# A change to a kernel

A Trainium2 kernel in raw Bass. Each change is traced through the code before it is run; then its result is given, and at the end why.

## The inputs

From the reference program:

~~~python
D_MODEL = 1024
BATCH = 1
SEQ = 256
DEPTH = 2
FOX_HEADS = 4
FOX_HEAD_DIM = 64
MOBA_HEADS = 4
MOBA_HEAD_DIM = 64
MOBA_BLOCK = 256
MOBA_TOPK = 3
MOBA_Q_CHUNK = 32
MLA_HEADS = 8
MLA_NOPE_DIM = 64
MLA_ROPE_DIM = 32
MLA_V_DIM = 64
MLA_Q_RANK = 256
MLA_KV_RANK = 128
ROPE_THETA = 10000.0
T5_BUCKETS = 32
T5_MAX_DISTANCE = 128
Q_BLOCK = 128
D_FF = -(-8 * D_MODEL // (3 * 256)) * 256
RMS_EPS = 1e-6
FOX_W = FOX_HEADS * FOX_HEAD_DIM
MOBA_W = MOBA_HEADS * MOBA_HEAD_DIM
MLA_W = MLA_HEADS * MLA_V_DIM
MIX_WIDTH = FOX_W + MOBA_W + MLA_W
IN_SIZES = (FOX_W, FOX_W, FOX_W, FOX_HEADS, MOBA_W, MOBA_W, MOBA_W, MLA_Q_RANK, MLA_KV_RANK, MLA_ROPE_DIM)
IN_WIDTH = 3 * FOX_W + FOX_HEADS + 3 * MOBA_W + MLA_Q_RANK + MLA_KV_RANK + MLA_ROPE_DIM
DEPTH_2 = 4
CHUNK = 64
N_MIXERS = 3
NORM_EPS = 1e-6
N_SUBLAYER_NORMS = 6
HG_EXPAND = 128
HG_HEADS = D_MODEL // HG_EXPAND
HG_F_DIM = HG_HEADS * HG_EXPAND
HG_V_DIM = D_MODEL // HG_HEADS
HG_BLOCK = 16
HG_MID = HG_BLOCK // 2
def setup_inputs(seed=0):
    out = dict(first_inputs(seed))
    for name, value in second_inputs(seed + 1).items():
        if name != "x":
            out[name + "_2"] = value
    return out
def setup_inputs(seed=0):
    import zlib
    import numpy as np
    out = dict(_drawn_inputs(seed))
    spreads = {}
    factors = {}
    for name, (base, spread) in spreads.items():
        noise = np.random.default_rng([zlib.crc32(name.encode()), seed]).standard_normal(out[name].shape)
        drawn = base * np.exp(spread * noise) if base else spread * noise
        out[name] = __import__('jax').numpy.asarray(drawn.astype(out[name].dtype))
    for name, factor in factors.items():
        out[name] = (out[name] * factor).astype(out[name].dtype)
    return out
~~~

## The kernel

This version passes the check below. Parts that the changes do not touch are left out, as marked.

~~~python
from contextlib import ExitStack, contextmanager
import numpy as np
import concourse.bass as bass
from concourse import mybir
F32 = mybir.dt.float32
F32R = mybir.dt.float32r
U32 = mybir.dt.uint32
ALU = mybir.AluOpType
ACT = mybir.ActivationFunctionType
AXX = mybir.AxisListType.X
P = 128
S = 256
# ... lines 13 to 99 left out
    def step(self, name, sem=None, by=1):
        sem = sem or self.own
        key = sem.name
        self.count[key] = self.count.get(key, 0) + by
        if name:
            self.table[name] = (sem, self.count[key], tuple(i for i, _, _ in self.loops))
        return by
# ... lines 107 to 110 left out
    def at(self, name, back=0):
        if name not in self.table:
            return 1
        sem, value, where = self.table[name]
        mine = {i: reg for i, reg, _ in self.loops}
        for i in where:
            if i not in mine:
                value += (self.trips[i] - 1) * self.per.get((i, sem.name), 0)
        if back:
            value -= back * self.per.get((self.loops[-1][0], sem.name), 0)
        for i in where:
            if i in mine:
                value = mine[i] * self.per.get((i, sem.name), 0) + value
        return value
    def units(self, value, which, ring=None):
# ... lines 126 to 134 left out
        before, r, n = dict(self.count), self.r, self.n
# ... lines 136 to 145 left out
def program(nc, A, out, table, per, trips):
    ctx = ExitStack()
    with ctx:
# ... lines 149 to 151 left out
        xn = sb("xn", [P, NT, D])
        tmp = sb("tmp", [P, D])
# ... lines 154 to 158 left out
        h_hi, h_lo = (h_both[:, :, i, :] for i in range(2))
# ... lines 160 to 169 left out
        at = [0]
# ... lines 171 to 190 left out
        vector_step, gpsimd_step = sem("vector_step"), sem("gpsimd_step")
# ... lines 192 to 224 left out
        rot = [xn[:, i // 2, 512 + (i % 2) * 256:768 + (i % 2) * 256] for i in range(4)]
# ... lines 226 to 233 left out
        osb = xn
        at[0] = 0
# ... lines 236 to 239 left out
        osq, hd = (tmp[:, i * 512:i * 512 + 512].rearrange("p (a b) -> p a b", a=2) for i in range(2))
# ... lines 241 to 251 left out
        ho = xn
        at[0] = 0
# ... lines 254 to 261 left out
        o_hi = [a_hi[:, 0:2, :]] + [h_hi[:, 2 * u:2 * u + 2, :] for u in range(1, 4)]
        o_lo = [a_lo[:, 0:2, :]] + [h_lo[:, 2 * u:2 * u + 2, :] for u in range(1, 4)]
# ... lines 264 to 266 left out
        do = xn
        at[0] = 0
        band = m([4, S + P])
        pu = m([4, NT, CH])
        def pooled_parts(g):
            if g == POOL_ORDER[0]:
                return a_hi[:, 0:2, :], a_lo[:, 0:2, :]
            return h_hi[:, 2 * g:2 * g + 2, :], h_lo[:, 2 * g:2 * g + 2, :]
        rows_c, ident_c = tmp[:, 0:P], tmp[:, P:P + 8]
        bucket = tmp[:, 3 * P:3 * P + T5_W]
        rows_v, rows_w = (xn[:, 1, i * P:i * P + P] for i in range(2))
# ... lines 278 to 303 left out
        def part_of(p):
            return 2 if unscaled(p) or modulated(p) else 4
        def modulated(p):
            return p in ("F0", "M1", "F1")
# ... lines 308 to 311 left out
        inverse_row = xn[:, 0, 0:S]
        inverse_diagonal = xn[:, 1, 0:S]
        gate_scaled = xn[:, 0, 2 * S:4 * S]
        low_part = xn[:, 1, 2 * S:4 * S]
# ... lines 316 to 449 left out
        def _(pe):
# ... lines 451 to 465 left out
            def stationary(o, name, ready=None, kt=KD, halfway=None):
                hi, lo = unit()
                for c in range(2):
                    if halfway and c:
                        halfway()
                    for k in range(kt):
# ... lines 472 to 474 left out
                        mm = mm3(o[:, c * S:c * S + S], hi[:, s], lo[:, s], h_hi[:, k, :], h_lo[:, k, :],
                                 k == 0, k == kt - 1)
                mm.then_inc(unit_multiplied, st.step(name, unit_multiplied))
            def stationary_wide(banks, name, halfway=None):
                hi, lo = unit()
                for c in range(2):
                    if halfway and c:
                        halfway()
                    for k in range(KD):
                        s = slice(k * CH + c * P, k * CH + c * P + P)
                        pe.matmul(B[banks[c]], hi[:, s], h_both[:, k, :, :].rearrange("p a b -> p (a b)"), start=k == 0, stop=False)
                        mm = pe.matmul(B[banks[c]][:, 0:S], lo[:, s], h_hi[:, k, :], start=False, stop=k == KD - 1)
# ... lines 487 to 559 left out
            def transposes(p, src, t, name="xn"):
                for k in range(KD):
                    n = part_of(p)
                    if name == "xn" and k % 4 == 0:
                        pe.wait_ge(vector_step, st.at(f"{p}.xn{t}.{k // 4}"))
# ... lines 565 to 569 left out
            def first_pair(p, works, turned=False):
                if modulated(p):
                    transposes(p, xn, 0)
# ... lines 573 to 576 left out
                    transposes(p, xn, 1)
# ... lines 578 to 587 left out
                else:
                    units = []
                    if not turned:
                        transposes(p, xn, 0)
                    for i, (work, name) in enumerate(works):
                        units.append(unit())
                        work(units[i], 0, p if i == 0 else None)
                        if i == 0 and not turned:
                            transposes(p, xn, 1)
# ... lines 597 to 599 left out
            def by_tokens(o, n):
                def work(w, t, ready, part=None, ks=range(KD)):
                    hi, lo = w
                    out = o[:, t * n:t * n + n]
                    for k in ks:
# ... lines 605 to 607 left out
                        if part == "rounded":
                            pe.matmul(out, h_hi[:, k, rows_of], hi[:, s], start=k == 0, stop=False)
                            mm = pe.matmul(out, h_lo[:, k, rows_of], hi[:, s], start=False, stop=False)
                        elif part == "rest":
                            mm = pe.matmul(out, h_hi[:, k, rows_of], lo[:, s], start=False, stop=k == KD - 1)
                        else:
                            mm = mm3(out, h_hi[:, k, rows_of], h_lo[:, k, rows_of], hi[:, s], lo[:, s], k == 0, k == KD - 1)
                    return mm
                return work
            def stationary_half(o, w, c, name=None):
                hi, lo = w
                for k in range(KD):
                    s = slice(k * CH + c * P, k * CH + c * P + P)
                    mm = mm3(o[:, c * S:c * S + S], hi[:, s], lo[:, s], h_hi[:, k, :], h_lo[:, k, :], k == 0, k == KD - 1)
                if name:
                    mm.then_inc(unit_multiplied, st.step(name, unit_multiplied))
            def moving_half(o, w, t, name=None):
                hi, lo = w
                for k in range(KD):
                    s = slice(k * CH, k * CH + CH)
                    mm = mm3(o[:, t * CH:t * CH + CH], h_hi[:, k, t * P:t * P + P], h_lo[:, k, t * P:t * P + P],
# ... lines 629 to 631 left out
            def ffn(p, after=lambda c: None):
# ... lines 633 to 664 left out
                for c in range(2):
                    for t in range(NT):
                        mm = pe.transpose(B[6][:, c * S + t * P:c * S + t * P + P],
                                          tmp[:, 2 * S + t * CH + c * P:2 * S + t * CH + c * P + P], ident[:, :])
# ... lines 669 to 688 left out
                into_y_pair(p, (f"{p}.last.down", f"{p}.end.down"), ((a_hi, a_lo), (h_hi, h_lo)), False, True,
                            last_inputs)
            def mixer1(l):
# ... lines 692 to 696 left out
                def at(e):
                    st.r = first + MIX_LOADS[l].index(e)
                first_pair(p, ((by_tokens(B[0], CH), f"{p}.c_q"), (by_tokens(B[1], CH), f"{p}.c_kv")), l == 0)
                at("v_f")
                moving([[(B[2 + t][:, 0:CH + 4], CH + 4)] for t in range(NT)], f"{p}.v_f", CH + 4, h_hi, h_lo, KD, CH + 4)
# ... lines 702 to 794 left out
                def out_unit(w, u, t):
                    return into_y_tile(t, *w, h_hi[:, 2 * u:2 * u + 2, :], h_lo[:, 2 * u:2 * u + 2, :], u == 0, False)
# ... lines 797 to 860 left out
                into_y_pair(p, (f"{p}.out3", f"{p}.out1"), [(h_hi[:, 2 * u:2 * u + 2, :], h_lo[:, 2 * u:2 * u + 2, :]) for u in (3, 1)],
# ... lines 862 to 871 left out
            def hgrn(p):
# ... lines 873 to 876 left out
                def moving_unit(u, e, c, halfway=None):
                    if c:
                        pe.wait_ge(st.sem_of(f"{p}.{e}{c - 1}.ev"), st.at(f"{p}.{e}{c - 1}.ev"))
                    moving([[(B[u][:, t * CH:t * CH + CH], CH)] for t in range(NT)], f"{p}.{e}{c}", CH, h_hi, h_lo, KD, CH, halfway)
                def scores(c):
# ... lines 882 to 889 left out
                    for h in range(2):
                        for t in range(NT):
                            ts = slice(t * P, t * P + P)
                            mm = pe.matmul(B[bi][:, (2 * h + t) * P:(2 * h + t) * P + P], k_r[c % 2][:, h, ts],
                                           q_r[c % 2][:, h, ts], start=True, stop=True)
# ... lines 895 to 912 left out
                def state_product(c):
# ... lines 914 to 916 left out
                    for h in range(2):
                        hh = 2 * c + h
                        mm = pe.matmul(B[bs][:, 2 * P + h * P:2 * P + h * P + P], ksT[:, h, :],
                                       hv[:, 0, hh * P:hh * P + P], start=True, stop=True)
                    mm.then_inc(tensor_step, st.step(f"{p}.s{c}"))
                def outputs(c):
                    bo = 1 if c == 3 else 5
                    pe.wait_ge(vector_step, st.at(f"{p}.atm{c}"))
                    for t in range(NT):
                        if t:
                            pe.wait_ge(vector_step, st.at(f"{p}.S0{c}"))
                        for h in range(2):
                            hh = 2 * c + h
                            o = B[bo][:, (2 * t + h) * P:(2 * t + h) * P + P]
                            mm = pe.matmul(o, atm[:, 2 * h + t, :], hv[:, t, hh * P:hh * P + P], start=True, stop=t == 0)
# ... lines 932 to 945 left out
                def out_pair(u):
# ... lines 947 to 951 left out
                    into_y_pair(p, (f"{p}.out{u}", f"{p}.out{u + 1}"),
                                [(h_hi[:, 2 * v:2 * v + 2, :], h_lo[:, 2 * v:2 * v + 2, :]) for v in (u, u + 1)],
# ... lines 954 to 1070 left out
            def pooling(p):
# ... lines 1072 to 1080 left out
                tokens = lambda u: moving([[(B[u][:, t * CH:t * CH + CH], CH)] for t in range(NT)], f"{p}.p{u}", CH, h_hi, h_lo, KD, CH)
# ... lines 1082 to 1100 left out
                for n in (0, 2):
                    pair = POOL_ORDER[n:n + 2]
                    into_y_pair(p, [f"{p}.out{v}" for v in pair],
                                [(h_hi[:, 2 * v:2 * v + 2, :], h_lo[:, 2 * v:2 * v + 2, :]) for v in pair], n == 0, n == 2,
# ... lines 1105 to 1123 left out
            pe.wait_ge(vector_step, st.at("M0.part.1"))
            bias_rows()
            for t in range(NT):
                pe.wait_ge(scalar_step, st.at(f"M0.xn{t}"))
                for k in range(KD):
                    mm = pe.transpose(B[4 + 2 * t + k // 4][:, (k % 4) * P:(k % 4) * P + P], xn[:, t, k * P:k * P + P], ident[:, :])
# ... lines 1130 to 1168 left out
        def _(act):
# ... lines 1170 to 1176 left out
            def copy(out, in_, scale=1.0):
                return act.activation(out, in_, ACT.Copy, scale=scale)
            def square(name, i, src):
                st.apart()
                act.drain()
                act.activation(junk[:, 0:src.shape[-1]], src, ACT.Square, accum_out=stat[:, 0, i:i + 1]).then_inc(scalar_step, st.step(name))
            def boundary(post, p, prev=None, lead=0):
                if unscaled(p):
                    act.wait_ge(st.sem_of(f"{post}.y0"), st.at(f"{post}.y0"))
                    square(f"{post}.psq0", 4, Yt[:, 0, :])
                    hi(lead)
                    to_h(p, 0)
                    act.wait_ge(st.sem_of(f"{post}.y1"), st.at(f"{post}.y1"))
                    square(f"{post}.psq1", 5, Yt[:, 1, :])
                    act.wait_ge(vector_step, st.at(f"{prev}0.1"))
                    square(f"{p}.sq0", 0, x[:, 0, :])
                    hi(lead)
                    to_h(p, 1)
                    act.wait_ge(vector_step, st.at(f"{prev}1.1"))
                    square(f"{p}.sq1", 1, x[:, 1, :])
                    return
                for t in range(NT):
                    if post:
                        act.wait_ge(st.sem_of(f"{post}.y{t}"), st.at(f"{post}.y{t}"))
                        square(f"{post}.psq{t}", 4 + t, Yt[:, t, :])
                    if lead and t == 0:
                        hi(lead)
                    if p and (t == 0 or not post):
                        act.wait_ge(vector_step, st.at(f"{prev}{t}"))
                        square(f"{p}.sq{t}", t, x[:, t, :])
                if p:
                    to_h(p, 0)
                    if post:
                        act.wait_ge(vector_step, st.at(f"{prev}1"))
                        square(f"{p}.sq1", 1, x[:, 1, :])
                    if p[0] == "F":
                        hi(lead)
                    to_h(p, 1)
            def by_token(out, bank):
                for t in range(NT):
                    mm = act.activation(out[:, t, :], bank[:, t * CH:t * CH + CH], ACT.Identity, scale=stat[:, 2, t:t + 1])
                return mm
            def move_inverse(p, out, bank):
                act.wait_ge(tensor_step, st.at(f"{p}.inverse"))
                copy(out, bank[:, 0:S]).then_inc(scalar_step, st.step(f"{p}.inverse.ev"))
            def to_h(p, t, a=None, b=None):
                a, b = gains(p) if a is None else (a, b)
                n = part_of(p)
                for g in range(KD // n):
                    act.wait_ge(tensor_step, st.at(f"{p}.tr{t}.{g}"))
                    if p == "M0":
                        act.wait_ge(vector_step, st.at(f"M0.ada0.{g}"))
# ... lines 1229 to 1234 stand in the diff
                    for c in range(2):
                        mm = copy(low_part[:, c * S:c * S + S], B[banks[c]][:, S:2 * S])
                    mm.then_inc(scalar_step, st.step(f"{p}.{tag}.{which}_low"))
                def body(tag, prev, before=True):
                    if before:
                        hi(2 * D)
                        hi(KD * CH)
                    act.wait_ge(unit_multiplied, st.at(f"{p}.{tag}.gate"))
                    if folded(p) and before:
                        move_low(p, tag, "gate", GATE_BANKS)
                        act.wait_ge(vector_step, st.at(f"{p}.{tag}.scaled"))
                        act.activation(tmp[:, 0:2 * S], gate_scaled, ACT.Silu).then_inc(scalar_step, st.step(f"{p}.{tag}.silu"))
                    elif folded(p):
                        act.wait_ge(gpsimd_step, st.at(f"{p}.rs"))
                        for t in range(NT):
                            mm = act.activation(tmp[:, t * S:t * S + S], B[0][:, t * S:t * S + S], ACT.Silu, scale=stat[:, 2, t:t + 1])
                        mm.then_inc(scalar_step, st.step(f"{p}.{tag}.silu"))
                    else:
                        act.activation(tmp[:, 0:2 * S], B[0], ACT.Silu).then_inc(scalar_step, st.step(f"{p}.{tag}.silu"))
                    hi(KD * CH)
                    if folded(p) and not before:
                        act.wait_ge(tensor_step, st.at(f"{p}.inverse"))
                        copy(inverse_row, B[2][:, 0:S]).then_inc(scalar_step, st.step(f"{p}.inverse.ev"))
                    if wide(p, tag):
                        act.wait_ge(unit_multiplied, st.at(f"{p}.{tag}.up"))
                        move_low(p, tag, "up", UP_BANKS)
                    act.wait_ge(vector_step, st.at(f"{p}.{tag}.mul"))
                    if before:
                        act.wait_ge(unit_multiplied, st.at(f"{p}.{tag}.down"))
                    else:
                        act.wait_ge(tensor_step, st.at(f"{p}.{tag}.turned"))
                    act.activation(a_hi[:, 0:2, :].rearrange("p a b -> p (a b)"), tmp[:, 2 * S:4 * S] if before else B[6], ACT.Copy)\
                        .then_inc(scalar_step, st.step(f"{p}.{tag}.ahi"))
                body("first", None, False)
                body("second", "first")
                after(1)
                if jobs_of(p):
                    prev = "second"
                    for c, tag in enumerate(chunks_of(p), 2):
                        body(tag, prev)
                        after(c)
                        prev = tag
                else:
                    with st.loop(p, NCH - 3, STEP_UNITS):
                        body("loop", "loop")
                hi(2 * D)
                act.wait_ge(unit_multiplied, st.at(f"{p}.last.gate"))
                if folded(p):
                    act.wait_ge(vector_step, st.at(f"{p}.last.scaled"))
                act.activation(tmp[:, 0:2 * S], gate_scaled if folded(p) else B[0], ACT.Silu).then_inc(scalar_step, st.step(f"{p}.last.silu"))
                hi(2 * D)
                act.wait_ge(vector_step, st.at(f"{p}.last.mul"))
                act.activation(h_hi[:, 0:2, :], shape3(tmp[:, 2 * S:4 * S], 2), ACT.Copy)\
# ... lines 1288 to 1297 left out
            def mixer1(l):
# ... lines 1299 to 1329 left out
                i.then_inc(scalar_step, st.step(f"{p}.latT.hh"))
# ... lines 1331 to 1368 left out
                def group_to_h(kind):
# ... lines 1370 to 1372 left out
                    for k in range(a // P, b // P):
                        i = act.activation(h_hi[:, k, :], B[group_banks(kind)[(k - a // P) // 2]][:, (k % 2) * S:(k % 2) * S + S],
# ... lines 1375 to 1410 left out
            def hgrn(p):
# ... lines 1412 to 1460 left out
                def turned(g):
                    for t in range(NT):
                        act.wait_ge(tensor_step, st.at(f"{p}o.tr{t}.{g}"))
                        for k in range(4 * g, 4 * g + 4):
                            i = act.activation(h_hi[:, k, t * P:t * P + P], B[hgrn_bank(t, g)][:, (k % 4) * P:(k % 4) * P + P],
                                               ACT.Identity, scale=col[:, C_GN + int(p[0]) // 3:C_GN + int(p[0]) // 3 + 1])
                        i.then_inc(scalar_step, st.step(f"{p}o.hh{t}.{g}"))
# ... lines 1468 to 1487 left out
            def diff(p):
# ... lines 1489 to 1507 left out
                def squares(u):
# ... lines 1509 to 1512 left out
                    act.activation(tmp[:, 0:2 * S], B[3], ACT.Square).then_inc(scalar_step, st.step(f"{p}.osq{u}"))
# ... lines 1514 to 1548 left out
            def pooling(p):
# ... lines 1550 to 1570 left out
                for g in POOL_ORDER:
                    act.wait_ge(st.sem_of(f"{p}o.tr{g}"), st.at(f"{p}o.tr{g}"))
                    for k in (2 * g, 2 * g + 1):
                        i = act.activation(h_hi[:, k, :], B[g][:, (k % 2) * S:(k % 2) * S + S], ACT.Identity,
                                           scale=col[:, C_PSCALE + k:C_PSCALE + k + 1])
                    i.then_inc(scalar_step, st.step(f"{p}o.hh{g}"))
# ... lines 1577 to 1590 left out
            for t in range(NT):
                act.wait_ge(gpsimd_step, st.at(f"M0.rs{t}"))
                act.activation(xn[:, t, :], x[:, t, :], ACT.Identity, scale=stat[:, 2, t:t + 1]).then_inc(scalar_step, st.step(f"M0.xn{t}"))
# ... lines 1594 to 1636 left out
        def _(dve):
# ... lines 1638 to 1640 left out
            def lo_part(a, b):
                s = st.n % RING
                return dve.tensor_tensor(w_lo[s][:, a:b], raw[st.r % RING][:, a:b], w_hi[s][:, a:b].bitcast(F32), ALU.subtract)
# ... lines 1644 to 1650 left out
            def lo(n):
                dve.wait_ge(unit_rounded, st.units(st.n + 1, 1))
                s = st.n % RING
                dve.tensor_tensor(w_lo[s][:, 0:n], raw[st.r % RING][:, 0:n], w_hi[s][:, 0:n].bitcast(F32),
                                          ALU.subtract).then_inc(unit_split, st.step("", unit_split))
                st.r += 1
                st.n += 1
            def ts(o, i, a, b, op0=ALU.mult, op1=ALU.add):
                return dve.tensor_scalar(o, i, a, b, op0, op1) if b is not None else \
                    dve.tensor_scalar(o, i, a, None, op0)
# ... lines 1661 to 1664 left out
            def pre(p, t):
                dve.wait_ge(gpsimd_step, st.at(f"{p}.rs{t}"))
                for g in range(2):
                    ts(xn[:, t, g * 512:g * 512 + 512], x[:, t, g * 512:g * 512 + 512], stat[:, 2, t:t + 1], None)\
                        .then_inc(vector_step, st.step(f"{p}.xn{t}.{g}"))
            def boundary(done, p, n=0, factor=1.0, lead=0):
                def post_norm(t):
                    dve.wait_ge(gpsimd_step, st.at(f"{done}.prs{t}"))
                    dve.wait_ge(st.sem_of(f"{done}.post"), st.at(f"{done}.post"))
                    if t:
                        dve.wait_ge(vector_step, st.at(f"{done}.x0"))
                    dve.scalar_tensor_tensor(tmp[:, :], Yt[:, t, :], stat[:, 2, 4 + t:5 + t], post[n][:, :],
                                             ALU.mult, ALU.mult)
                    dve.drain()
                    dve.scalar_tensor_tensor(x[:, t, :], tmp[:, :], factor, x[:, t, :], ALU.mult, ALU.add)\
                        .then_inc(vector_step, st.step(f"{done}.x{t}"))
                def post_norm_halves(t):
                    dve.wait_ge(gpsimd_step, st.at(f"{done}.prs{t}"))
                    dve.wait_ge(st.sem_of(f"{done}.post"), st.at(f"{done}.post"))
                    if t:
                        dve.wait_ge(vector_step, st.at(f"{done}.x0"))
                    for g in range(2):
                        s = slice(g * 512, g * 512 + 512)
                        dve.scalar_tensor_tensor(tmp[:, s], Yt[:, t, s], stat[:, 2, 4 + t:5 + t], post[n][:, s],
                                                 ALU.mult, ALU.mult)
                        dve.drain()
                        dve.scalar_tensor_tensor(x[:, t, s], tmp[:, s], factor, x[:, t, s], ALU.mult, ALU.add)\
                            .then_inc(vector_step, st.step(f"{done}.x{t}.{g}"))
                    st.alias(f"{done}.x{t}", f"{done}.x{t}.1")
                if unscaled(p):
                    post_norm_halves(0)
                    to_h(p, 0)
                    lo_first(p, lead)
                    post_norm_halves(1)
                    to_h(p, 1)
                    lo_second(lead)
                    return
                post_norm(0)
                if modulated(p):
                    lo_first(p, lead)
                    pre(p, 0)
                    post_norm(1)
                    to_h(p, 0)
                    lo_second(lead)
                    pre(p, 1)
                    to_h(p, 1)
                    return
                if p:
                    pre(p, 0)
                post_norm(1)
                if p:
                    dve.wait_ge(vector_step, st.at(f"{done}.x1"))
                    to_h(p, 0)
                    pre(p, 1)
                    lo(lead)
                    to_h(p, 1)
            def to_h(p, t, a=None, b=None):
                a, b = gains(p) if a is None else (a, b)
                for g in range(KD // part_of(p)):
                    to_h_part(p, t, g, a, b)
# ... lines 1725 to 1743 stand in the diff
                    i.then_inc(vector_step, st.step(f"{p}.h{t}.{g}"))
            def ffn(p, lead, after=lambda c: None):
                def jobs(place):
                    for n, (what, i) in enumerate(jobs_of(p).get(place, ()), job_number(p, place, 0) or 0):
                        dve.wait_ge(job_loaded[n % RING], 16 * (n // RING + 1))
                        if n:
                            dve.wait_ge(job_summed, n)
                        v = job_raw[n % RING]
                        if what == "gate":
                            o = acc[:, D:2 * D]
                            dve.scalar_tensor_tensor(o, v[:, 0:D], col[:, C_C + 2 * i:C_C + 2 * i + 1], o, ALU.mult, ALU.add)\
                                .then_inc(vector_step, st.step(f"{p}.even{i}"))
                            dve.wait_ge(vector_step, st.at(f"{p}.even{i}"))
                            dve.scalar_tensor_tensor(o, v[:, D:2 * D], col[:, C_C + 2 * i + 1:C_C + 2 * i + 2], o, ALU.mult, ALU.add)\
                                .then_inc(job_summed, st.step(f"{p}.acc2", job_summed))
                        else:
                            o = acc if what else acc_next
                            if i == 0:
                                dve.wait_ge(bias_loaded, st.at(f"M1.bias{what}"))
                            dve.scalar_tensor_tensor(o, v, col[:, C_C + i:C_C + i + 1], o, ALU.mult, ALU.add)\
                                .then_inc(job_summed, st.step(f"M1.acc{what}", job_summed))
                def join(tag, which, banks):
                    dve.wait_ge(scalar_step, st.at(f"{p}.{tag}.{which}_low"))
                    for c in range(2):
                        s = slice(c * S, c * S + S)
                        i = tt(gate_scaled[:, s], B[banks[c]][:, 0:S], low_part[:, s], ALU.add)
                    i.then_inc(vector_step, st.step(f"{p}.{tag}.{which}_joined"))
                    dve.wait_ge(vector_step, st.at(f"{p}.{tag}.{which}_joined"))
                def scaled(tag):
                    if folded(p):
                        dve.wait_ge(unit_multiplied, st.at(f"{p}.{tag}.gate"))
                        if tag == "second":
                            dve.wait_ge(scalar_step, st.at(f"{p}.inverse.ev"))
                        if wide(p, tag):
                            join(tag, "gate", GATE_BANKS)
                        tt(shape3(gate_scaled, 2), shape3(gate_scaled if wide(p, tag) else B[0], 2),
                           inverse_row.unsqueeze(1).to_broadcast([P, 2, S]), ALU.mult)\
                            .then_inc(vector_step, st.step(f"{p}.{tag}.scaled"))
                def body(tag, prev, before=True, c=0):
                    if before:
                        lo(2 * D)
                        scaled(tag)
                    jobs(f"E{c}")
                    lo(KD * CH)
                    if before:
                        dve.wait_ge(vector_step, st.at(f"{p}.{prev}.act", int(tag == "loop")))
                    dve.wait_ge(scalar_step, st.at(f"{p}.{tag}.silu"))
                    dve.wait_ge(unit_multiplied, st.at(f"{p}.{tag}.up"))
                    if wide(p, tag):
                        join(tag, "up", UP_BANKS)
                    tt(tmp[:, 2 * S:4 * S], tmp[:, 0:2 * S], gate_scaled if wide(p, tag) else B[1], ALU.mult)\
                        .then_inc(vector_step, st.step(f"{p}.{tag}.mul"))
# ... lines 1796 to 1800 left out
                    tt(flat(a_lo[:, 0:2, :]), tmp[:, 2 * S:4 * S] if before else B[6], flat(a_hi[:, 0:2, :].bitcast(F32)), ALU.subtract)\
# ... lines 1802 to 1821 left out
                tt(tmp[:, 2 * S:4 * S], tmp[:, 0:2 * S], B[1], ALU.mult)\
                    .then_inc(vector_step, st.step(f"{p}.last.mul"))
                dve.wait_ge(scalar_step, st.at(f"{p}.last.ahi"))
                tt(h_lo[:, 0:2, :], shape3(tmp[:, 2 * S:4 * S], 2), h_hi[:, 0:2, :].bitcast(F32), ALU.subtract)\
# ... lines 1826 to 1855 left out
            def first_mac(k):
# ... lines 1857 to 1859 left out
                i = dve.scalar_tensor_tensor(acc, v, c, acc, ALU.mult, ALU.add) if k else ts(acc, v, c, None)
# ... lines 1861 to 1876 left out
            def direct_part():
                dve.wait_ge(scalar_step, st.at("L0.col"))
                dve.wait_ge(tensor_step, st.at("M0.direct"))
                tt(col[:, C_PART:C_PART + KD], B[3][:, 0:KD], col[:, C_BIAS:C_BIAS + KD], ALU.add).then_inc(vector_step, st.step("M0.part.0"))
                dve.scalar_tensor_tensor(col[:, C_PART + KD:C_PART + 2 * KD], B[3][:, KD:2 * KD], 1.0,
                                         col[:, C_BIAS + KD:C_BIAS + 2 * KD], ALU.add, ALU.add).then_inc(vector_step, st.step("M0.part.1"))
            def first_half_modulation(g):
                dve.wait_ge(vector_step, st.at("M0.part.1"))
# ... lines 1885 to 1888 left out
                dve.drain()
                tt(col[:, s(C_MIXA)], col[:, s(C_PART + KD)], col[:, s(C_MIX)], ALU.mult).then_inc(vector_step, st.step(f"M0.ada0.{g}"))
            def first_modulation(l):
                dve.wait_ge(scalar_step, st.at(f"L{l}.col"))
                dve.wait_ge(tensor_step, st.at(f"M{l}.cols0"))
                ts(col[:, C_MIXB:C_MIXB + KD], B[3][:, 0:KD], 1.0, None)
# ... lines 1895 to 1902 left out
            def mixer1(l):
                p = f"M{l}"
                first = st.r - 2
                def at(e):
                    st.r = first + MIX_LOADS[l].index(e)
# ... lines 1908 to 1917 left out
                heads = lambda dst, b, name: (
                    ts(dst[0:HD, 0:4:2, :], shape3(b[0:HD, :], 2), 1.0, None),
                    ts(dst[HD:P, 1:4:2, :], shape3(b[HD:P, :], 2), 1.0, None).then_inc(vector_step, st.step(name)))
# ... lines 1921 to 1924 left out
                for t in range(NT):
                    ts(lat[:, t, 0:CH], lat[:, t, 0:CH], stat[:, 2, 2 * t:2 * t + 1], None)
                    ts(lat[:, t, CH:CH + P], lat[:, t, CH:CH + P], stat[:, 2, 2 * t + 1:2 * t + 2], None).then_inc(vector_step, st.step(f"{p}.latn{t}"))
                mac_of(1)
                lo_of("uq")
                dve.wait_ge(scalar_step, st.at(f"{p}.latT.hh"))
                for k in range(3):
                    i = dve.scalar_tensor_tensor(a_lo[:, k, :], B[4 + k // 2][:, (k % 2) * S:(k % 2) * S + S],
                                                 col[:, C_QLAT + k:C_QLAT + k + 1], a_hi[:, k, :].bitcast(F32),
                                                 ALU.mult, ALU.subtract)
# ... lines 1935 to 1939 left out
                ts(qlat[:, 1, :, :].rearrange("p h d -> p (h d)")[:, 0:512], B[3], 1.0, None).then_inc(vector_step, st.step(f"{p}.uq.ev1"))
                lo_of("k_f")
                for c in range(2):
                    dve.wait_ge(unit_multiplied, st.at(f"{p}.ukv{c}"))
                    for t in range(NT):
                        v = B[[(0, 4), (5, 1)][c][t]].rearrange("p (h d) -> p h d", h=4)
                        ts(klat[:, t, 4 * c:4 * c + 4, 0:HD], v[:, :, 0:HD], 1.0, None)
                        ts(vc[:, t, c * CH:c * CH + CH].rearrange("p (h d) -> p h d", h=4), v[:, :, HD:P], 1.0, None).then_inc(vector_step, st.step(f"{p}.ukv{c}.ev"))
# ... lines 1948 to 1965 left out
                def move_keys(g):
                    dve.wait_ge(tensor_step, st.at(f"{p}.ctk{g}"))
                    ts(kcT[0:MLA_QK, 2 * g:2 * g + 2, :], shape3(B[7][0:MLA_QK, :], 2), 1.0, None).then_inc(vector_step, st.step(f"{p}.ck{g}"))
# ... lines 1969 to 1977 left out
                def normed(kind):
                    n, a, b = GROUPS[kind]
                    dve.wait_ge(gpsimd_step, st.at(f"{p}.ors.{kind}"))
                    for t in range(NT):
                        ts(osb[:, t, a:b], osb[:, t, a:b], stat[:, 2, 3 * t + n:3 * t + n + 1], None).then_inc(vector_step, st.step(f"{p}.on.{kind}"))
                def group_to_h(kind):
                    n, a, b = GROUPS[kind]
                    dve.wait_ge(scalar_step, st.at(f"{p}.ohh.{kind}"))
                    for k in range(a // P, b // P):
                        i = dve.scalar_tensor_tensor(h_lo[:, k, :], B[group_banks(kind)[(k - a // P) // 2]][:, (k % 2) * S:(k % 2) * S + S],
                                                     col[:, C_GROUP + k:C_GROUP + k + 1], h_hi[:, k, :].bitcast(F32), ALU.mult, ALU.subtract)
                    i.then_inc(vector_step, st.step(f"{p}.oh.{kind}"))
                for s in range(19):
# ... lines 1991 to 2024 left out
                    elif s == 12:
                        dve.wait_ge(tensor_step, st.at(f"{p}.cols1"))
                        ts(col[:, C_FFNB:C_FFNB + KD], B[4][:, 0:KD], 1.0, None).then_inc(vector_step, st.step(f"{p}.ada1"))
# ... lines 2028 to 2049 left out
            def hgrn(p):
# ... lines 2051 to 2054 left out
                def forget(c):
# ... lines 2056 to 2062 left out
                    for h in range(2):
                        k = 2 * c + h + 8 * layer
                        ts(hf[:, h, :], hf[:, h, :], col[:, C_OML + k:C_OML + k + 1], col[:, C_LBV + k:C_LBV + k + 1]).then_inc(vector_step, st.step(f"{p}.f{c}.{h}"))
                    dve.wait_ge(vector_step, st.at(f"{p}.f{c}.1"))
                    ts(flat(hk), flat(hf), -1.0, 1.0).then_inc(vector_step, st.step(f"{p}.k{c}"))
                    follow()
                def sums_of(c):
# ... lines 2070 to 2076 left out
                    ts(ends[:, :, 1:NHB + 1], flat(hb)[:, HB - 1:2 * S:HB].rearrange("p (a b) -> p a b", a=4), 1.0, None)\
                        .then_inc(vector_step, st.step(f"{p}.ends{c}"))
                    tt(blocks(hd), blocks(hb), blocks(hb)[:, :, HB // 2:HB // 2 + 1].to_broadcast(full), ALU.subtract)
# ... lines 2080 to 2085 left out
                    tt(gaps.rearrange("p a (i j) -> p a i j", i=NHB), after.unsqueeze(3).to_broadcast(grid),
                       after.unsqueeze(2).to_broadcast(grid), ALU.subtract).then_inc(vector_step, st.step(f"{p}.gaps{c}"))
                    tt(blocks(hl), blocks(hb)[:, :, HB - 1:HB].to_broadcast(full), blocks(hb), ALU.subtract)
                    dve.wait_ge(vector_step, st.at(f"{p}.gaps{c}"))
                    ts(flat(gaps), flat(gaps), 0.0, None, ALU.min).then_inc(vector_step, st.step(f"{p}.dl{c}"))
# ... lines 2091 to 2122 left out
                def state(c):
# ... lines 2124 to 2126 left out
                    ts(flat(S0), B[3 if c == 3 else 7][:, 2 * P:4 * P], 1.0, None).then_inc(vector_step, st.step(f"{p}.S0{c}"))
                def heads_of(c):
                    return ho[:, :, c * CH:c * CH + CH].rearrange("p t (h d) -> p t h d", h=2)
                def gated(c):
# ... lines 2131 to 2135 left out
                    ts(hstat[:, 4:8], hstat[:, 0:4], 1.0 / P, EPS).then_inc(vector_step, st.step(f"{p}.oms{c}"))
# ... lines 2137 to 2147 left out
                def turned(g):
                    gn = col[:, C_GN + layer:C_GN + layer + 1]
                    for t in range(NT):
                        dve.wait_ge(scalar_step, st.at(f"{p}o.hh{t}.{g}"))
                        for k in range(4 * g, 4 * g + 4):
                            i = dve.scalar_tensor_tensor(h_lo[:, k, t * P:t * P + P], B[hgrn_bank(t, g)][:, (k % 4) * P:(k % 4) * P + P],
                                                         gn, h_hi[:, k, t * P:t * P + P].bitcast(F32), ALU.mult, ALU.subtract)
# ... lines 2155 to 2183 left out
            def diff(p):
                dve.wait_ge(vectors_loaded, st.at(f"{p}.const"))
                for h in range(DIFF_H):
                    ts(dbias[:, h, :], cdist, -(2.0 ** (-8.0 * (h + 1) / DIFF_H)), None)
# ... lines 2188 to 2208 left out
                tt(lam2[:, 4:5], lam2[:, 3:4], lam2[:, 2:3], ALU.subtract)
                ts(col[:, C_SUBS:C_SUBS + 1], col[:, C_SUBLN:C_SUBLN + 1], 1.0 - lam_init, None)
                dve.drain()
                ts(lam2[:, 5:6], lam2[:, 4:5], -lam_init, None, ALU.add)
# ... lines 2213 to 2223 left out
                def combine(j):
# ... lines 2225 to 2230 left out
                    dve.drain()
                    ts(dt1[:, j % 2, 0:w], dp[:, (i + 1) % 4, 0:w], dstat[:, 2, i + 1:i + 2], lam2[:, 5:6],
                       ALU.mult, ALU.mult)
                    dve.drain()
                    dve.scalar_tensor_tensor(dw[:, j % 2, 0:w], dp[:, i % 4, 0:w], dstat[:, 2, i:i + 1],
                                                     dt1[:, j % 2, 0:w], ALU.mult, ALU.add).then_inc(vector_step, st.step(f"{p}.w{j}"))
                def sums(u):
                    dve.wait_ge(scalar_step, st.at(f"{p}.osq{u}"))
                    dve.tensor_reduce(dstat[:, 3, 8 * u:8 * u + 4], tmp[:, 0:2 * S].rearrange("p (a b) -> p a b", a=4), AXX, ALU.add)\
# ... lines 2240 to 2245 left out
                def to_out(u):
                    dve.wait_ge(scalar_step, st.at(f"{p}.ohh{u}"))
                    dve.scalar_tensor_tensor(o_lo[u], shape3(B[(7, 7, 0, 1)[u]], 2), col[:, C_SUBS:C_SUBS + 1],
                                             o_hi[u].bitcast(F32), ALU.mult, ALU.subtract).then_inc(vector_step, st.step(f"{p}.oh{u}"))
# ... lines 2250 to 2276 left out
            def pooling(p):
                def to_group(g):
                    dve.wait_ge(scalar_step, st.at(f"{p}.pth{g}"))
                    hi, low = pooled_parts(g)
                    tt(low, shape3(B[g], 2), hi.bitcast(F32), ALU.subtract)\
                        .then_inc(vector_step, st.step(f"{p}.pt{g}"))
                def to_out(g):
                    dve.wait_ge(scalar_step, st.at(f"{p}o.hh{g}"))
                    for k in (2 * g, 2 * g + 1):
                        i = dve.scalar_tensor_tensor(h_lo[:, k, :], B[g][:, (k % 2) * S:(k % 2) * S + S],
                                                     col[:, C_PSCALE + k:C_PSCALE + k + 1],
                                                     h_hi[:, k, :].bitcast(F32), ALU.mult, ALU.subtract)
# ... lines 2289 to 2305 left out
            mx, sm = xn[:, 0, 0:8], xn[:, 0, 8:16]
            def lower_bounds_in():
                dve.wait_ge(scalar_step, st.at("W.col"))
                tt(mx, lb(0), lb(1), ALU.max)
                for i in (2, 3):
                    dve.drain()
                    tt(mx, mx, lb(i), ALU.max)
                dve.drain()
                for i in range(4):
                    tt(lb(i), lb(i), mx, ALU.subtract).then_inc(vector_step, st.step("lb.in"))
            def lower_bounds():
                dve.wait_ge(scalar_step, st.at("lb.exp"))
                tt(sm, lb(0), lb(1), ALU.add)
                for i in (2, 3):
                    dve.drain()
                    tt(sm, sm, lb(i), ALU.add)
                dve.drain()
                dve.reciprocal(mx, sm)
                dve.drain()
                for i in range(4):
                    tt(lb(i), lb(i), mx, ALU.mult)
                dve.drain()
                tt(sm, lb(0), lb(1), ALU.add)
                dve.drain()
                tt(sm, sm, lb(2), ALU.add)
                dve.drain()
                tt(sm, sm, lb(3), ALU.add)
                dve.drain()
                v = lambda i: col[:, C_LBV + 8 * i:C_LBV + 8 * i + 8]
                tt(v(0), lb(0), lb(0), ALU.subtract)
                tt(v(1), sm, lb(0), ALU.subtract)
                dve.drain()
                ts(col[:, C_OML:C_OML + 16], col[:, C_LBV:C_LBV + 16], -1.0, 1.0)
# ... lines 2339 to 2347 left out
            first_half_modulation(1)
            lo_second(LEAD)
            to_h_part("M0", 0, 1)
            lo(LEAD)
            to_h("M0", 1)
            def between_chunks(c):
                if c == 3:
                    lower_bounds_in()
                elif c == 5:
                    lower_bounds()
                    gate_gain("F0", post[1], "F0.rows2", "F0.gain")
                elif c == 9:
                    first_modulation(1)
            def gate_of_last(c):
                if c == 7:
                    gate_gain("F1", post[1], "F1.rows2", "F1.gain")
            mixer1(0)
            boundary("M0", "F0", 0, 1.0, LEAD)
            ffn("F0", LEAD, between_chunks)
            boundary("F0", "M1", 1, 1.0, LEAD)
            mixer1(1)
            boundary("M1", "F1", 0, 1.0, LEAD)
            ffn("F1", LEAD, gate_of_last)
            boundary("F1", names[0], 1, 1.0, LEAD)
            for s, p in enumerate(names):
                more = s + 1 < len(names)
                if p[1] == "m":
                    (hgrn, diff, pooling)[int(p[0]) % 3](p)
                else:
                    ffn(p, LEAD if more else 0)
                boundary(p, names[s + 1] if more else None, s % 2, 1.0 if p[1] == "m" else 0.5, LEAD if more else 0)
        @block.gpsimd
        def _(pool):
            st = steps(pool, gpsimd_step)
            def rms(name, after, i0, i1, n, i2=1):
                pool.wait_ge(scalar_step, st.at(after))
                st.apart()
                a = slice(i0, i1, i2)
                pool.tensor_scalar(stat[:, 1, a], stat[:, 0, a], 1.0 / n, EPS, ALU.mult, ALU.add).then_inc(gpsimd_step, st.step(f"{name}.ms"))
                pool.wait_ge(gpsimd_step, st.at(f"{name}.ms"))
                st.apart()
                pool.tensor_tensor(stat[:, 2, a], stat[:, 1, a], half_power[:, 0:(i1 - i0 + i2 - 1) // i2],
                                           ALU.pow).then_inc(gpsimd_step, st.step(name))
            def folded_rms(post, t):
                pool.wait_ge(scalar_step, st.at(f"{post}.psq{t}"))
                i = 4 + t
                pool.tensor_scalar(stat[:, 1, i:i + 1], stat[:, 0, i:i + 1], 1.0 / D, stat[:, 3, t:t + 1], ALU.mult, ALU.add)\
                    .then_inc(gpsimd_step, st.step(f"{post}.prs{t}.ms"))
                pool.wait_ge(gpsimd_step, st.at(f"{post}.prs{t}.ms"))
                pool.tensor_tensor(stat[:, 2, i:i + 1], stat[:, 1, i:i + 1], half_power[:, 0:1], ALU.pow)\
                    .then_inc(gpsimd_step, st.step(f"{post}.prs{t}"))
# ... lines 2399 to 2408 stand in the diff
                    if folded(post):
                        folded_rms(post, t)
                    elif post:
                        rms(f"{post}.prs{t}", f"{post}.psq{t}", 4 + t, 5 + t, D)
                    if p and not unscaled(p) and not (modulated(p) and t):
                        rms(f"{p}.rs{t}", f"{p}.sq{t}", t, t + 1, D)
                if modulated(p):
                    unshifted(p, 0)
                    rms(f"{p}.rs1", f"{p}.sq1", 1, 2, D)
                    unshifted(p, 1)
                if unscaled(p):
                    rms(f"{p}.rs", f"{p}.sq1", 0, 2, D)
                    pool.wait_ge(gpsimd_step, st.at(f"{p}.rs"))
                    for t in range(NT):
                        d = pool.tensor_scalar(inverse_diagonal[:, t * P:t * P + P], ident[:, :], stat[:, 2, t:t + 1], 0.0, ALU.mult, ALU.add)
                    d.then_inc(gpsimd_step, st.step(f"{p}.diagonal"))
                    pool.tensor_scalar(stat[:, 3, 0:2], stat[:, 1, 0:2], EPS, 0.0, ALU.mult, ALU.add).then_inc(gpsimd_step, st.step(f"{p}.eps"))
                    pool.wait_ge(gpsimd_step, st.at(f"{p}.eps"))
            def acc_bias(third, l, o):
                pool.memset(o, 0.0).then_inc(gpsimd_step, st.step(f"M{l}.zero{third}"))
                pool.wait_ge(gpsimd_step, st.at(f"M{l}.zero{third}"))
                pool.dma_start(o[0:1, :], A["b_ada"][l:l + 1, third * ADA_W:third * ADA_W + ADA_W])\
                    .then_inc(bias_loaded, st.step(f"M{l}.bias{third}", bias_loaded, 16))
            def vec(t, l):
                return t[l:l + 1, :].rearrange("a (k p) -> (a k) p", p=P)
            def group_norm(p, kind):
                n, a, b = GROUPS[kind]
                both = slice(n, n + 4, 3)
                pool.wait_ge(scalar_step, st.at(f"{p}.osq.{kind}1"))
                st.apart()
                pool.tensor_scalar(stat[:, 1, both], stat[:, 0, both], 1.0 / (b - a), EPS, ALU.mult, ALU.add)\
                    .then_inc(gpsimd_step, st.step(f"{p}.oms.{kind}"))
                pool.wait_ge(gpsimd_step, st.at(f"{p}.oms.{kind}"))
                st.apart()
                pool.tensor_tensor(stat[:, 2, both], stat[:, 1, both], half_power[:, 0:2], ALU.pow)\
                    .then_inc(gpsimd_step, st.step(f"{p}.ors.{kind}"))
            def mixer1(l):
                p = f"M{l}"
                if l == 0:
                    pool.wait_ge(tensor_step, st.at("M0.cols0.1"))
                    acc_bias(1, 0, acc)
                for n, i0, w in (("q", 0, CH), ("k", 1, P)):
                    pool.wait_ge(scalar_step, st.at(f"{p}.sqk1"))
                    st.apart()
                    pool.tensor_scalar(stat[:, 1, i0:4:2], stat[:, 0, i0:4:2], 1.0 / w, EPS, ALU.mult, ALU.add).then_inc(gpsimd_step, st.step(f"{p}.lms{n}"))
                pool.wait_ge(gpsimd_step, st.at(f"{p}.lmsk"))
                st.apart()
                pool.tensor_tensor(stat[:, 2, 0:4], stat[:, 1, 0:4], half_power[:, 0:4], ALU.pow).then_inc(gpsimd_step, st.step(f"{p}.rsl"))
                pool.wait_ge(scalar_step, st.at(f"{p}.gates.ev"))
                st.apart()
                pool.wait_ge(forget_loaded, st.at(f"L{l}.forget"))
# ... lines 2460 to 2470 left out
                for h in range(2):
                    c = SUM_ROWS[h]
                    pool.tensor_tensor(logf[:, :, c:c + 33:32], ft[:, 0, :, h:4:2], ft[:, 1, :, h:4:2], ALU.subtract)\
# ... lines 2474 to 2479 left out
                for tag, v, heads in (("q", qlat, MLA_H), ("k", None, 1)):
# ... lines 2481 to 2495 left out
                    pool.tensor_tensor(o1, r[0], r[1], ALU.subtract)
# ... lines 2497 to 2670 left out
~~~

## The check

Each version is built for the chip and then run in the instruction-level simulator with its race detector on. The run must end, and the outputs must be finite and agree with the reference within bounds. A version can fail by a data race, a semaphore race, a deadlock, NaN or inf, wrong values, a read of memory that it has not written, or a refusal by the build. The simulator fills memory that was never written with NaN and refuses most reads of bytes that still belong to an earlier tile. The race detector takes semaphore waits and drains, with what follows from them, as order. Queue order serves between TensorE's matmuls and transposes, except in the row-tile case below; on another engine it does not order a compute instruction's write after an earlier compute instruction's read, whatever the distance. It also counts as data races, when nothing orders them, two engines on one PSUM bank and 32-partition quadrant, reads included; two matmuls from different row tiles of one tiling mode into one bank and quadrant; and two Pool instructions in which different Q7 cores both read or both write the same 16 partitions, the cores being counted from each operand's start partition. A wait on an engine's compute instruction covers its earlier compute instructions. Most reads of SBUF or PSUM bytes last written under another tensor's name are refused, padding included.

## Change 1, to the kernel above

~~~diff
--- before.py
+++ after.py
@@ -1229,6 +1229,8 @@
                     for k in range(n * g, n * g + n):
                         i = act.activation(h_hi[:, k, t * P:t * P + P], turned_bank(p, t, k), ACT.Identity,
                                            scale=a(k), bias=b(k) if b else 0.0)
+                        if modulated(p) and k == 2 * g:
+                            i.then_inc(scalar_step, st.step(f"{p}.he{t}.{g}"))
                     i.then_inc(scalar_step, st.step(f"{p}.hh{t}.{g}"))
             def ffn(p, lead, after=lambda c: None):
                 def move_low(p, tag, which, banks):
@@ -1725,19 +1727,27 @@
             def to_h_part(p, t, g, a=None, b=None):
                     a, b = gains(p) if a is None else (a, b)
                     n = part_of(p)
-                    dve.wait_ge(scalar_step, st.at(f"{p}.hh{t}.{g}"))
                     part = lambda k: turned_bank(p, t, k)
                     if modulated(p):
+                        k = 2 * g + 1
+                        dve.wait_ge(scalar_step, st.at(f"{p}.hh{t}.{g}"))
+                        ts(xn[:, t, k * P:k * P + P], part(k), a(k), b(k))
+                        dve.drain()
+                        dve.tensor_tensor(h_lo[:, k, t * P:t * P + P], xn[:, t, k * P:k * P + P],
+                                          h_hi[:, k, t * P:t * P + P].bitcast(F32), ALU.subtract)
                         dve.wait_ge(gpsimd_step, st.at(f"{p}.unshifted{t}.{g}"))
-                    elif b:
+                        k = 2 * g
+                        dve.scalar_tensor_tensor(h_lo[:, k, t * P:t * P + P], part(k), a(k), xn[:, t, k * P:k * P + P], ALU.mult, ALU.subtract)\
+                            .then_inc(vector_step, st.step(f"{p}.h{t}.{g}"))
+                        return
+                    dve.wait_ge(scalar_step, st.at(f"{p}.hh{t}.{g}"))
+                    if b:
                         for k in range(n * g, n * g + n):
                             ts(tmp[:, k * P:k * P + P], part(k), a(k), b(k))
                         dve.drain()
                     for k in range(n * g, n * g + n):
                         o, h = h_lo[:, k, t * P:t * P + P], h_hi[:, k, t * P:t * P + P].bitcast(F32)
-                        if modulated(p):
-                            i = dve.scalar_tensor_tensor(o, part(k), a(k), xn[:, t, k * P:k * P + P], ALU.mult, ALU.subtract)
-                        elif b:
+                        if b:
                             i = dve.tensor_tensor(o, tmp[:, k * P:k * P + P], h, ALU.subtract)
                         else:
                             i = dve.scalar_tensor_tensor(o, part(k), a(k), h, ALU.mult, ALU.subtract)
@@ -2399,10 +2409,10 @@
             def unshifted(p, t):
                 _, b = gains(p)
                 for g in range(4):
-                    pool.wait_ge(scalar_step, st.at(f"{p}.hh{t}.{g}"))
-                    for k in (2 * g, 2 * g + 1):
-                        i = pool.tensor_scalar(xn[:, t, k * P:k * P + P], h_hi[:, k, t * P:t * P + P].bitcast(F32), b(k), 0.0,
-                                               ALU.subtract, ALU.add)
+                    pool.wait_ge(scalar_step, st.at(f"{p}.he{t}.{g}"))
+                    k = 2 * g
+                    i = pool.tensor_scalar(xn[:, t, k * P:k * P + P], h_hi[:, k, t * P:t * P + P].bitcast(F32), b(k), 0.0,
+                                           ALU.subtract, ALU.add)
                     i.then_inc(gpsimd_step, st.step(f"{p}.unshifted{t}.{g}"))
             def boundary(post, p):
                 for t in range(NT):
~~~

### Trace

1. Hunks in order.
 - ACT `to_h`: for modulated p (F0, M1, F1) the activation at k == 2g increments `scalar_step` under the new name `he{t}.{g}`. The `hh` increment stays on the last k.
 - DVE `to_h_part`: the modulated path handles k = 2g+1 alone, through `xn[:, t, k]`, a drain and a subtract into `h_lo`. After `unshifted{t}.{g}` it does k = 2g with the old form, increments `h{t}.{g}` and returns. The other path loses its modulated branches.
 - Pool `unshifted`: waits on `he` in place of `hh`, and writes only `xn[:, t, 2g]`.

2. ACT increments. `part_of` gives 2 for these p, so g runs over 0..3. For g=0, k=0 takes `he{t}.0` and k=1 takes `hh{t}.0`; for g=2, k=4 and k=5; for g=3, k=6 and k=7. Could one activation carry both? No: `i` is rebound at k = 2g+1 before `hh` is attached. `st.step` is called in program order, so `he` is one value n and `hh` is n+1. All later values on `scalar_step` shift by one each, and `at` looks them up by name.

3. Could a wait on `he` be met by another increment? The shown increments of `scalar_step` come from ACT, and the Trainium skill's PSUM page calls ScalarE's queue strict FIFO. The count n is reached only with the k = 2g activation. M0 is outside `modulated`, so it makes no `he` and nobody waits on one. No loop encloses these boundaries in the printed lines. No second incrementer appears, so the count has one meaning.

4. Pool's data. `pool.tensor_scalar(xn[:, t, k * P:k * P + P], h_hi[:, k, t * P:t * P + P].bitcast(F32), b(k), ...)` reads `h_hi` block k = 2g. The activation carrying `he` writes exactly that block: g=0 block 0, g=3 block 6. Does it overwrite `xn` under a transpose? ACT waits `tr{t}.{g}` before the first activation of the group, and the group's transposes read xn blocks 2g and 2g+1, so that read is over. Pool touches SBUF only, so the earlier start adds no PSUM access.

5. DVE's new write: `ts(xn[:, t, k * P:k * P + P], part(k), a(k), b(k))` with k = 1, 3, 5, 7. Earlier accessors of that block are DVE's own `pre` write and PE's transpose read. The chain `pre` → `xn{t}` increment → PE → `tr` → ACT → `hh` → DVE orders both. Pool no longer touches odd blocks, so `unshifted` for g runs beside it on bytes 512 away: g=0 has Pool on columns 0..127 and DVE on 128..255. For t=1 in `boundary`, `pre(p, 1)` precedes `to_h(p, 1)`, and `to_h(p, 0)` uses row t=0 only.

6. Same-engine read after write: the subtract reads `xn` that the `ts` just wrote. The Trainium skill's VectorE page warns that the implicit per-op flush does not protect this. An explicit `dve.drain()` stands between them, which the check takes as order.

7. PSUM: does the `ts` now read a bank while ACT reads it? DVE still waits `hh{t}.{g}` before `part(k)`, and ACT has by then finished both activations of the group. Could ACT or PE be in the same bank for group g+1? `turned_bank` is left out. Before the change DVE already read group g after `hh{t}.{g}` and `unshifted{t}.{g}`, and nothing printed held ACT from group g+1 at that time: ACT waits only for `tr{t}.{g+1}`. The order between a DVE read of group g and ACT or PE on the next one was therefore absent then too. The new read begins earlier in time but has the same predecessors except Pool's instruction, which restrained neither ACT nor PE. The shared-bank question has the same answer on either side of the change.

8. Successors of the new accesses. `h{t}.{g}` is attached to the even block's `scalar_tensor_tensor`, issued after the odd subtract; a wait on it covers earlier DVE instructions. So PE matmuls reading `h_lo` odd blocks are covered. Later users of xn (`osb`, `rot`, `rows_v`, `mx`) previously had to follow DVE's read of both blocks, which was the instruction carrying or preceding the same `h` increment. The odd-block write and read sit before that increment too.

9. Lost order: Pool no longer knows `hh{t}.{g}`. Inside `unshifted`, nothing needs odd `h_hi`. `rms(f"{p}.rs1", ...)` waits `sq1`, an ACT instruction issued after `to_h(p, 0)`, so all t=0 `hh` are covered there. For t=1, g=3, only the k=7 activation is left unseen by Pool. In M1, Pool's `mixer1` first waits `sqk1`, which needs projections made from that h. In F0 and F1 Pool's following lines are left out; no printed one touches k=7's operands.

10. Deadlock: DVE for t=0, g waits `hh`, then `unshifted`; Pool waits `he`; ACT waits `tr`; PE waits `xn`. Pool reaches `unshifted(p, 0)` after `prs1` and `rs0`, whose inputs come from ACT squares issued before `to_h(p, 0)`. DVE issues `post_norm(1)` before `to_h(p, 0)`, so ACT's later `sq1` gets its x1. No edge points backward.

11. Values. Odd: lo = (part·a + b) − hi, where hi is ACT's rounded scale-and-bias. Even: lo = part·a − (hi − b), as before. Both leave the fp32 residue. ACT's affine rounds once, while DVE's form may round the product and sum separately, a difference at fp32 ulp scale. M0 with b keeps its `tmp` path, and p without b keeps the last branch.

12. Legality: one PSUM tensor input to `ts`; two SBUF inputs starting at partition 0 in the subtract; `xn` is already a `ts` target in `pre`, and `h_hi` is bitcast to F32 as in the other branch. The buffers are existing ones, so no space grows.

13. Weighing: the riskiest access is DVE's write of odd xn blocks after PE's transposes, closed by `dve.wait_ge(scalar_step, st.at(f"{p}.hh{t}.{g}"))` behind `tr{t}.{g}`, with `dve.drain()` closing the read back. What remains unseen is `turned_bank` and Pool's ffn lines. The forecast is that the version passes.

Verdict before the run: it passes the check (chance of passing: 88 in 100).

### Result

The version passed the check. It also gave the right result on a Trainium2 chip.

## Why change 1 passed

A near version failed with a data race:

~~~text
RaceCondition: Single-core race (core 0)
WRITE(tmp) without proper synchronization with prior op READ(tmp) which is DVE instruction #202, but this WRITE is only synchronized with DVE instructions through #201.
Prior Instruction I-16259 : DVE TensorScalarPtr out=[dt.float32@x_set+1024:[[2048, 128], [1, 1024]]] in=[dt.float32@tmp_set:[[1024, 128], [1, 1024]], 1, dt.float32@x_set+1024:[[2048, 128], [1, 1024]]] op0=AluOpType.mult reverse0=False op1=AluOpType.add reverse1=False apply_transpose=False is_tensor_scalar_addr=False is_scalar_tensor_tensor=True is_tensor_tensor_scan=False negate_second_output=False  update:S[vector_step]++1
[cut]
~~~

From that version to this one:

~~~diff
--- before.py
+++ after.py
@@ -1732,7 +1732,7 @@
                         k = 2 * g + 1
                         dve.wait_ge(scalar_step, st.at(f"{p}.hh{t}.{g}"))
-                        ts(tmp[:, k * P:k * P + P], part(k), a(k), b(k))
+                        ts(xn[:, t, k * P:k * P + P], part(k), a(k), b(k))
                         dve.drain()
-                        dve.tensor_tensor(h_lo[:, k, t * P:t * P + P], tmp[:, k * P:k * P + P],
+                        dve.tensor_tensor(h_lo[:, k, t * P:t * P + P], xn[:, t, k * P:k * P + P],
                                           h_hi[:, k, t * P:t * P + P].bitcast(F32), ALU.subtract)
                         dve.wait_ge(gpsimd_step, st.at(f"{p}.unshifted{t}.{g}"))
~~~

The case could most easily have broken at DVE's scratch for the odd block. `ts(xn[:, t, k * P:k * P + P], part(k), a(k), b(k))` overwrites a block that PE's transposes read. That read is ordered: `pre` increments `xn{t}`, PE waits for it, ACT waits for `tr{t}.{g}`, and DVE waits for `hh{t}.{g}` before writing. `dve.drain()` then orders the subtract's read behind the write.

The near version differs only in using `tmp` as scratch. Its message names the earlier read: a DVE instruction with output `x_set+1024` and input all 1024 columns of `tmp`, which is the second `scalar_tensor_tensor` of `post_norm(1)`. The racing write is likely the first `ts(tmp...)` of the following `to_h(p, 0)`; the message does not print it. The drain inside `post_norm` covers only the instructions before that read, which fits "only synchronized with DVE instructions through #201". `hh0.0` does not help, because ACT issues `to_h(p, 0)` before it waits for `x1`.

The deciding rule comes from the check: off TensorE, queue order does not order a compute instruction's write after an earlier compute instruction's read. The branch after `modulated` waits for `{done}.x1` before `to_h(p, 0)`; the modulated branch has no such wait. The near version on a chip: not run.

The trace in hindsight. Step 5 decided it: it lists the earlier accessors of the odd `xn` blocks and follows `pre`, PE, `tr`, ACT and `hh` back to DVE. Step 6 adds the drain for the read back. Step 7 rested on the left-out `turned_bank`, and step 9 on left-out Pool lines of F0 and F1; the pass leaves the simulator with no fault in either. The trace did not ask why the scratch is `xn` when the other branch uses `tmp`, which is the point the near version's run exposes.

To carry over. When a change adds a scratch write on DVE, find the last read of that buffer on the same engine, and check that a drain or a semaphore chain begun after that read reaches the write. Here a chain through PE and ACT closed it for `xn`, and nothing closed it for `tmp`.
